# A change to a kernel

A Trainium2 kernel in Tile. Each change is traced through the code before it is run; then its result is given, and at the end why.

## The inputs

From the reference program:

~~~python
D_MODEL = 2048
BATCH = 1
SEQ = 256
DEPTH = 2
GRID_W = 64
CTX_LEN = 256
N_MIXERS = 4
NORM_EPS = 1e-6
POOL_WINDOWS = (2, 4, 8, 16)
POOL_GROUP = D_MODEL // len(POOL_WINDOWS)
NA_HEAD_DIM = 64
NA_HEADS = D_MODEL // NA_HEAD_DIM
NA_KH = 8
NA_KW = 16
ROPE_BASE = 10000.0
SG_CHUNK = 128
SG_WIDTH = D_MODEL
SG_GROUPS = 16
RW_HEAD_DIM = 64
RW_HEADS = D_MODEL // RW_HEAD_DIM
RW_DECAY_LORA = max(32, int(round(1.8 * D_MODEL ** 0.5 / 32)) * 32)
RW_ICLR_LORA = max(32, int(round(1.8 * D_MODEL ** 0.5 / 32)) * 32)
RW_GATE_LORA = max(32, int(round(0.6 * D_MODEL ** 0.8 / 32)) * 32)
RW_GN_EPS = 64e-5
D_FF = 5504
kernel_name = "hybrid_pool_natten_gmlp_rwkv7_dit"
~~~

The reference program's inputs, by name, type and shape:

~~~text
x: float32 [1, 256, 2048]
c: float32 [1, 2048]
ctx: float32 [1, 256, 2048]
c_ctx: float32 [2048]
norm1_g: float32 [2, 2048]
norm2_g: float32 [2, 2048]
w_mod: float32 [2, 2048, 12288]
b_mod: float32 [2, 12288]
ffn_w_gate: float32 [2, 2048, 5504]
ffn_w_up: float32 [2, 2048, 5504]
ffn_conv_w: float32 [2, 3, 5504]
ffn_conv_b: float32 [2, 5504]
ffn_w_down: float32 [2, 5504, 2048]
final_norm_g: float32 [2048]
pool_w: float32 [1, 4, 512, 512]
pool_b: float32 [1, 2048]
pool_scale: float32 [1, 2048]
na_w_qkv: float32 [1, 2048, 6144]
na_rpb: float32 [1, 32, 15, 31]
na_w_o: float32 [1, 2048, 2048]
sg_w_in: float32 [0, 2048, 4096]
sg_b_in: float32 [0, 4096]
sg_norm_g: float32 [0, 2048]
sg_w_s: float32 [0, 16, 128, 128]
sg_b_s: float32 [0, 16, 128]
sg_w_o: float32 [0, 2048, 2048]
rw_mu: float32 [0, 2, 6, 2048]
rw_w_rkv: float32 [0, 3, 2048, 2048]
rw_w0: float32 [0, 2, 2048]
rw_w1: float32 [0, 2, 2048, 96]
rw_w2: float32 [0, 2, 96, 2048]
rw_a0: float32 [0, 2, 2048]
rw_a1: float32 [0, 2, 2048, 96]
rw_a2: float32 [0, 2, 96, 2048]
rw_g1: float32 [0, 2048, 256]
rw_g2: float32 [0, 256, 2048]
rw_k_k: float32 [0, 2048]
rw_k_a: float32 [0, 2048]
rw_r_k: float32 [0, 32, 64]
rw_ln_g: float32 [0, 2048]
rw_ln_b: float32 [0, 2048]
rw_w_o: float32 [0, 2048, 2048]
~~~

## The kernel

This version passes the check below. Parts that the changes do not touch are left out, as marked.

~~~python
from contextlib import ExitStack
import numpy as np
import concourse.bass as bass
import concourse.tile as tile
from concourse import mybir
from concourse.masks import make_identity
from concourse._compat import with_exitstack
F32 = mybir.dt.float32
F32R = mybir.dt.float32r
AF = mybir.ActivationFunctionType
ALU = mybir.AluOpType
AX = mybir.AxisListType
PSUM = bass.MemoryType.PSUM
P = 128
D = 2048
KT = D // P
T = 256
F = 5504
NF = F // P
H = 32
W = 64
EPS = 1e-6
MASKED = -1.0e30
BAND = 160
NK = BAND + T
PAD = 8
POOL_WINDOWS = (2, 4, 8, 16)
NS = 8
NC = 6
LEAD = 18
RATE = 20
PMAX = 30
PACE = 3.5
NRH = 3
GATES = (16, 22)
_VEC = [
# ... lines 37 to 42 left out
_OFF = {}
# ... lines 44 to 47 left out
NVEC = _n
@with_exitstack
def kernel_body(ctx: ExitStack, tc: tile.TileContext, xT, cxT, wmod, wg, wu, wd, wp,
                         wq, wv, wo, vec, cc, rope, inv, strips, out):
    nc = tc.nc
    main = ctx.enter_context(tc.tile_pool(name="main", bufs=1))
    wst = ctx.enter_context(tc.tile_pool(name="wst", bufs=3))
    whp = ctx.enter_context(tc.tile_pool(name="whp", bufs=3))
    ap0 = ctx.enter_context(tc.tile_pool(name="ap0", bufs=1))
    pp = ctx.enter_context(tc.tile_pool(name="pp", bufs=1, space=PSUM))
    nbank = [None]
    def bank(tag, name):
        if tag == "d" and nbank[0] is not None:
            nbank[0] += 1
            if nbank[0] % 4 == 0:
                tag = "m"
        return pp.tile([P, 512], F32, tag=tag, bufs={"gu": 4, "d": 3, "m": 1}[tag], name=name)
    def flat(a):
        return a.rearrange("p s t -> p (s t)")
    vt = main.tile([P, NVEC], F32, name="vt")
    nc.sync.dma_start(vt, vec)
    def V(name):
        a, b = _OFF[name]
        return vt[:, a:b]
    ones = main.tile([P, P], F32, name="ones")
    nc.gpsimd.memset(ones, 1.0)
    minus_half = main.tile([P, 4], F32, name="minus_half")
    nc.gpsimd.memset(minus_half, -0.5)
    ident = main.tile([P, P], F32, name="ident")
    make_identity(nc, ident)
    sc2 = main.tile([P, KT, 2], F32, name="sc2")
    nc.sync.dma_start(sc2, cc)
    nc.scalar.activation(sc2, sc2, AF.Silu)
    hl = main.tile([P, KT, T], F32, name="hl")
# ... lines 82 to 84 left out
    RING = {"wst": 3, "wm": 2, "wa": 1}
    rooms = ["wst"] * 3 + ["wm"] * 2 + ["wa"]
    def lend(ks):
        rooms[:] = [r for r in rooms if r in RING or r in ks] + [k for k in ks if k not in rooms]
    def stage(name):
        r = rooms.pop(0)
        rooms.append(r)
        if r in RING:
            return wst.tile([P, 1024], F32, tag=r, bufs=RING[r], name=name)
        return ap0.tile([P, 1024], F32, tag=f"A{r}", name=name)
    LAST = [None]
    def load(src, cols, name):
        ts = []
        for j in range(0, cols, 1024):
            n = min(1024, cols - j)
            t = stage(f"{name}_{j}")
            LAST[0] = nc.sync.dma_start(t[:, :n], src(j, j + n)).ins
            ts.append((t, n))
        return ts
    def split(ts, name, share=0):
        parts = []
        for j, (t, n) in enumerate(ts):
# ... lines 107 to 109 left out
            hi = pool.tile([P, 1024], F32R, tag="wh", name=f"{name}h{j}")
            lo = pool.tile([P, 1024], F32R, tag="wl", name=f"{name}l{j}")
# ... lines 112 to 118 left out
        return parts
    def ld(src, name, share=0):
        return split(load(lambda a, b: src[:, a:b], 2048, name), name, share)
    modT = {}
    both = (0, 1)
    def by_row(ps, at):
        return ps.rearrange("p (i j c) -> p i c j", i=4, j=4)[:, :, at : at + 2, :]
    def finish_mod(l, ch, mt):
        which, q = divmod(ch, 4)
        mt2 = flat(mt)
        nc.vector.tensor_tensor(mt2, mt2, V(f"bm_{l}")[:, 8 * ch : 8 * ch + 8], op=ALU.add)
        if which in (1, 4):
            nc.vector.scalar_tensor_tensor(mt2, mt2, 1.0, V(f"g{1 if which == 1 else 2}_{l}")[:, 8 * q : 8 * q + 8],
                                           op0=ALU.add, op1=ALU.mult)
        modT[l, ch] = mt
    def mod_pe(chs, sc, pool):
        ps = bank("m", f"mod{chs[0]}")
        for c, ch in enumerate(chs):
            for g in range(4):
# ... lines 138 to 144 left out
                if ch == chs[-1] and g == 3:
                    ev = pool.tile([P, 512], F32, tag="t2", name=f"modev{ch}")
# ... lines 147 to 149 left out
        with tc.high_priority() if ch in (0, 4, 8, 16) else ExitStack():
# ... lines 151 to 153 left out
            for c, ch in enumerate(chs):
                r = main.tile([P, 4, 2], F32, name=f"modT0_{ch}")
                nc.vector.tensor_reduce(out=r, in_=by_row(p2, 2 * c), axis=AX.X, op=ALU.add)
                finish_mod(0, ch, r)
    m0 = main.tile([P, 4, 4, 2], F32, name="modT0")
    for q in range(4):
        modT[0, 20 + q] = m0[:, q]
    m1 = main.tile([P, 24, 4, 2], F32, name="modT1")
    for ch in range(24):
        modT[1, ch] = m1[:, ch]
    def mod_pieces(pool):
        sums = pool.tile([P, 32, 16], F32, name="modr")
# ... lines 166 to 168 left out
        def fold(acc, at, name):
            t = f0.tile([P, 512], F32, tag="t2", name=f"modu_{name}")
            nc.vector.transpose(t, acc)
            ins = nc.vector.tensor_reduce(out=sums[:, at], in_=t.rearrange("p (k r) -> p k r", r=32), axis=AX.X,
                                          op=ALU.add)
            folded[:] = [ins.ins]
        tags = ["wm"] * 2
        def staged(name):
            tags.append(tags.pop(0))
            if tags[-1] == "macc":
                return pool.tile([P, 1024], F32, tag="macc", bufs=1, name=name)
            return wst.tile([P, 1024], F32, tag="wm", bufs=RING["wm"], name=name)
        def sums_of(name):
            return wst.tile([P, 1024], F32, tag="wa", bufs=1, name=name).rearrange("p (s n) -> p s n", s=2)
# ... lines 183 to 216 left out
        def second_gates():
# ... lines 218 to 233 left out
            for k in range(0, KT, 2):
                t = staged(f"back{k}").rearrange("p (k s t) -> p k s t", k=2, s=2)
                nc.sync.dma_start(t, home[k // 4][:, k % 4 : k % 4 + 2])
                for kk in range(2):
                    for s in both:
                        v = (hc if s else hl)[:, k + kk, :]
                        nc.vector.scalar_tensor_tensor(v, v, M(0, 5, k + kk, s), t[:, kk, s, :], op0=ALU.mult, op1=ALU.add)
                yield 1.5
            tags.append("macc")
        def spread(lo, n, c, name):
            with tc.high_priority():
                ps = bank("d", name)
                nc.tensor.matmul(ps[:, : 16 * n], flat(quad), flat(sums[:, lo : lo + n]), start=True, stop=True)
            v = ps[:, : 16 * n].rearrange("p (c s i b) -> p c s i b", s=2 if c == 0 else 1, i=4, b=4)
            for b in range(4):
                own = slice(32 * b, 32 * b + 32)
                for s in both if c == 0 else (0,):
                    q = slice(c, c + (n // 2 if c == 0 else n))
                    nc.vector.tensor_tensor(m1[own, q, :, s], v[own, :, s, :, b], dup[0][own, q, :, s], op=ALU.add)
            s = slice(0, 2 if c == 0 else 1)
            q = m1[:, 4:8, :, s] if c == 0 else m1[:, 16:20, :, s]
            g = dup[1 if c == 0 else 2][:, :, :, s]
            nc.vector.scalar_tensor_tensor(q, q, 1.0, g, op0=ALU.add, op1=ALU.mult)
# ... lines 257 to 261 left out
        yield 0.5
        spread(0, 16, 0, "modt_a")
        spread(16, 16, 8, "modt_b")
        yield 0.5
    def M(l, which, k, s):
        return modT[l, which * 4 + k // 4][:, k % 4, s : s + 1]
    class Norm:
        def __init__(self, streams, pool, name, ends=1):
            self.streams, self.pool, self.name, self.ends = streams, pool, name, ends
            self.n = T * len(streams)
            self.acc = None
            self.last = []
            self.sq = {}
        def add(self, h_of, k, streams=None):
            if k not in self.sq:
                self.sq[k] = self.pool.tile([P, 512], F32, tag="t2", name=f"{self.name}q{k}")
                if k >= KT - self.ends:
                    self.last.append(self.sq[k])
            sq = self.sq[k]
            streams = streams or self.streams
            with self.urgent(k):
                for s in streams:
                    nc.scalar.activation(sq[:, T * s : T * s + T], h_of(s)[:, k, :], AF.Square)
                if self.acc is None:
                    self.acc = sq
                elif k < KT - self.ends:
                    q = slice(T * streams[0], T * streams[-1] + T)
                    nc.vector.tensor_tensor(self.acc[:, q], self.acc[:, q], sq[:, q], op=ALU.add)
        def urgent(self, k):
            return tc.high_priority() if self.ends > 1 and k >= KT - self.ends - 1 else ExitStack()
        def totals(self, js=None):
            js = js or range(self.n // P)
            nj = len(js)
            sqs = [self.acc] + self.last
            na = len(sqs)
            ps = bank("d", f"{self.name}s{js[0]}")
            for i, sq in enumerate(sqs):
                for j, at in enumerate(js):
                    nc.tensor.matmul(ps[:, na * j + i : na * j + i + 1], sq[:, P * at : P * at + P], ones[:, 0:1],
                                     start=True, stop=True)
            v = main.tile([P, 4], F32, name=f"{self.name}v{js[0]}")[:, :nj]
            nc.vector.tensor_reduce(out=v, in_=ps[:, 0 : na * nj].rearrange("p (j a) -> p j a", a=na), axis=AX.X, op=ALU.add)
            nc.vector.tensor_scalar(v, v, 1.0 / D, EPS, op0=ALU.mult, op1=ALU.add)
            return v
        def power(self, v):
            nc.gpsimd.tensor_tensor(v, v, minus_half[:, : v.shape[1]], op=ALU.pow)
        def spread(self, v, js, pb):
            dg = self.pool.tile([P, 512], F32, tag="t2", name=f"{self.name}d{js[0]}")
            for i, j in enumerate(js):
                nc.vector.tensor_scalar(dg[:, P * i : P * i + P], ident, v[:, j : j + 1], None, op0=ALU.mult)
            n = P * len(js)
            nc.tensor.matmul(pb[:, :n], ones, dg[:, :n], start=True, stop=True)
            return pb
        def rstd(self):
            v = self.totals()
            self.power(v)
            return self.spread(v, range(self.n // P), bank("d", f"{self.name}b"))
        def one(self, s):
            with tc.high_priority():
                v = self.totals(range(2 * s, 2 * s + 2))
                self.power(v)
                return self.spread(v, range(2), bank("d", f"{self.name}b{s}"))
    A = {}
    def normalise(l, which, h_of, streams, rstd, pool, ks=range(KT), keep=A):
        for k in ks:
            keep[k] = ap0.tile([P, 2, 2, T], F32R, tag=f"A{k}", name=f"A{k}_{l}_{which}")
        y = None
        for s, k in [(s, k) for s in streams for k in ks] if l else [(s, k) for k in ks for s in streams]:
            a = keep[k]
            if l or s == streams[0]:
                y = pool.tile([P, 2, T], F32, tag="t2", name=f"nrm{l}{which}{k}_{s}")
            if True:
                nc.vector.scalar_tensor_tensor(y[:, s], h_of(s)[:, k, :], M(l, which + 1, k, s),
                                               rstd[s] if type(rstd) is list else rstd[:, T * s : T * s + T],
                                               op0=ALU.mult, op1=ALU.mult)
                hi, lo, v = a[:, 0, s, :], a[:, 1, s, :], y[:, s]
                if l == 1 and s == 0:
                    hi, lo, v = by_column(hi), by_column(lo), v.rearrange("p (r c) -> p r c", c=W)
                nc.scalar.activation(hi, v, AF.Identity, bias=M(l, which, k, s))
                if l == 0 and k % 2 and k < 12:
                    nc.scalar.activation(y[:, s], y[:, s], AF.Identity, bias=M(l, which, k, s))
                    nc.gpsimd.tensor_tensor(a[:, 1, s, :], y[:, s], a[:, 0, s, :].bitcast(F32), op=ALU.subtract)
                    continue
                ins = nc.vector.scalar_tensor_tensor(lo, v, M(l, which, k, s), hi.bitcast(F32),
                                                     op0=ALU.add, op1=ALU.subtract)
            if l == 1 and (s, k) == (0, 1):
                hold[:] = [ins.ins]
    chunks = [list(range(f, min(f + 4, NF))) for f in range(0, NF, 4)]
    v_first = []
    dram = ctx.enter_context(tc.tile_pool(name="dram", bufs=1, space=bass.MemoryType.DRAM))
    band = [[dram.tile([4, P, BAND], F32, name=f"band{q}_{hb}") for hb in range(H // 4)] for q in range(2)]
    def band_pieces():
        for hb in range(H // 4):
            for q in range(2):
                for r in range(4):
                    rows = slice(W * (r % 2) + 32 * q, W * (r % 2) + 32 * q + 32)
                    a = 2 - 2 * (r // 2)
                    src = strips[4 * hb : 4 * hb + 4, rows, :].rearrange("h q (a c) -> h q a c", c=W)
                    dst = band[q][hb].rearrange("h (q r) (a c) -> h q r a c", r=4, a=4)
                    for h in range(4):
                        nc.sync.dma_start(dst[h, :, r], src[h, :, a : a + 4, 24 * q : 24 * q + 40])
                    yield
    moves = band_pieces()
    with ExitStack() as ph0:
        p0 = ph0.enter_context(tc.tile_pool(name="p0", bufs=1, reuse_waits="tile"))
        f0 = ph0.enter_context(tc.tile_pool(name="f0", bufs=6, reuse_waits="tile"))
        hc = p0.tile([P, KT, T], F32, name="hc")
        away = ph0.enter_context(tc.tile_pool(name="away", bufs=1, space=bass.MemoryType.DRAM))
        home = [away.tile([P, 4, 2, T], F32, name=f"home{g}") for g in range(4)]
        def h_of(s):
            return hc if s else hl
        def act_tile(name, dt):
            return f0.tile([P, 2, 512], dt, tag="act", bufs=7, name=name)
        PART = {}
        wsh = p0.tile([P, 2, NS, 2], F32, name="wsh")
        def late(f):
            res = []
            for q in range(2):
                if f < NC:
                    r = PART[f][:, q]
                    nc.gpsimd.tensor_tensor(r, r, late_norm[0], op=ALU.mult)
                else:
                    with ExitStack() as now:
                        if f == NC:
                            now.enter_context(tc.high_priority())
                        r = f0.tile([P, 512], F32, tag="t2", name=f"late{f}_{q}")
                        nc.vector.tensor_tensor(r, HELD[f, q], late_norm[0], op=ALU.mult)
                for s in both:
                    v = r[:, T * s : T * s + T]
                    nc.scalar.activation(v, v, AF.Identity, bias=wsh[:, q, f, s : s + 1])
                res.append(r)
            return res
        def gate0(f, pg, pu):
            g1 = f0.tile([P, 2, T], F32, tag="t2", name=f"g1_{f}")
            nc.scalar.activation(flat(g1), pg, AF.Identity, scale=V("cw1_0")[:, f : f + 1], bias=V("cb_0")[:, f : f + 1])
            pg3 = pg.rearrange("p (s t) -> p s t", s=2)
            nc.vector.scalar_tensor_tensor(g1[:, :, 1:T], pg3[:, :, 0 : T - 1], V("cw0_0")[:, f : f + 1],
# ... lines 399 to 401 left out
            sg = f0.tile([P, 512], F32, tag="t2", name=f"sg_{f}")
            nc.scalar.activation(sg, flat(g1), AF.Silu)
            nc.vector.tensor_tensor(sg, sg, pu, op=ALU.mult)
            if f == NS - 1:
                a = mp.tile([P, 2, 512], F32R, tag="macc", bufs=1, name=f"act_{f}")
# ... lines 407 to 410 left out
            nc.scalar.copy(a[0], sg)
            nc.vector.tensor_tensor(a[1], sg, a[0].bitcast(F32), op=ALU.subtract)
            return a, sg
        acts = {}
        HELD = {}
        late_norm = []
        with ExitStack() as phs:
            st = phs.enter_context(tc.tile_pool(name="st", bufs=2, reuse_waits="tile"))
            sc = st.tile([P, 32 * KT + 30], F32, bufs=1, name="sc")
            nc.gpsimd.memset(sc, 0.0)
            nc.vector.tensor_copy(sc[:, 30:].rearrange("p (k c) -> p k c", c=32)[:, :, 0:2], sc2)
            for g in range(4):
                nc.sync.dma_start(hl[:, 4 * g : 4 * g + 4, :], xT[:, 4 * g : 4 * g + 4, :])
                nc.sync.dma_start(hc[:, 4 * g : 4 * g + 4, :], cxT[:, 4 * g : 4 * g + 4, :])
            n1 = Norm(both, f0, "n1")
            for k in range(KT):
                n1.add(h_of, k)
            pr = n1.rstd()
            rs1 = st.tile([P, 512], F32, bufs=1, name="rs1")
            nc.scalar.copy(rs1, pr)
            n2 = Norm(both, p0, "n2")
            n2.acc = p0.tile([P, 512], F32, name="n2acc")
            nc.gpsimd.memset(n2.acc, 0.0)
            n2.pool = f0
            WP = T + 2 * PAD
            pads = []
            for j in range(2):
                t = st.tile([P, 2, WP], F32, bufs=1, name=f"pad{j}")
# ... lines 439 to 441 left out
            for j in range(2):
                t = st.tile([P, 158], F32, bufs=1, name=f"sh{j}")
                nc.gpsimd.memset(t, 0.0)
                shs.append(t)
            READY = set()
            shifted = []
            added = []
            def shifts(g):
                READY.add(g)
                v = shs[g % 2][:, 30:].rearrange("p (k c) -> p k c", c=32)
                shifted[:] = [nc.vector.tensor_copy(v[:, :, 0:2], modT[0, 12 + g]).ins]
            def mods():
                for g in range(4):
                    for chs in ([g, 4 + g], [8 + g], [16 + g], [12 + g]) if g else ([4], [0], [8], [16], [12]):
                        yield from mod_pe(chs, sc, f0)
                    shifts(g)
            pump0 = mods()
            done = [0]
            def need(n):
                while done[0] < n:
                    next(pump0, None)
                    done[0] += 1
            STEPS = (9, 9, 9, 9, 13, 13, 17, 17)
            def windows(pad, win, name):
                src, w = pad, 1
                while w < win:
                    n = WP - 2 * w + 1
                    if w == 1:
                        dst = st.tile([P, 2, WP], F32, tag="ws", name=name)[:, 0 : pad.shape[1]]
                    nc.vector.tensor_tensor(dst[:, :, :n], src[:, :, :n], src[:, :, w : w + n], op=ALU.add)
                    src, w = dst, 2 * w
                return src, PAD - win // 2
            def pooled(pf, pad, inv_t, win, name):
                src, o = windows(pad, win, name)
                for s in both:
                    nc.gpsimd.tensor_tensor(pf[:, s, :], src[:, s, o : o + T], inv_t, op=ALU.mult)
                nc.vector.tensor_tensor(pf, pf, pad[:, :, PAD : PAD + T], op=ALU.subtract)
            def parts_of(pf, k):
                ph = ap0.tile([P, 2, 2, T], F32R, tag=f"A{k}", name=f"ph{k}")
                nc.scalar.copy(ph[:, 0], pf)
                nc.vector.tensor_tensor(ph[:, 1], pf, ph[:, 0].bitcast(F32), op=ALU.subtract)
                return ph
            def pool_mm(ps, parts, pa, i, m):
                hi, lo = parts[i // 2]
                c = 512 * (i % 2) + P * m
                rh, rl = flat(pa[i][:, 0]), flat(pa[i][:, 1])
                nc.tensor.matmul(ps, hi[:, c : c + P], rh, start=(i == 0), stop=False)
                nc.tensor.matmul(ps, hi[:, c : c + P], rl, start=False, stop=False)
                nc.tensor.matmul(ps, lo[:, c : c + P], rh, start=False, stop=(i == 3))
            def mixer(g):
                win = POOL_WINDOWS[g]
                inv_t = st.tile([P, T], F32, bufs=1, tag="inv", name=f"inv{g}")
                nc.sync.dma_start(inv_t, inv[:, g, :])
                gsc = st.tile([P, 8], F32, bufs=1, name=f"gsc{g}")
                gbi = st.tile([P, 8], F32, bufs=1, name=f"gbi{g}")
                pa = []
                banks = []
                if g == 0:
                    z = ap0.tile([P, 1024], F32, tag="A6", name="z")[:, 0:T]
# ... lines 501 to 506 left out
                    for k in range(4):
                        if k % 2 == 0:
                            room = ap0.tile([P, 2, 2, T], F32, tag=f"A{4 + k // 2}", name=f"pf{k}")
# ... lines 510 to 529 left out
                for i in range(4 if g else 0):
                    k = 4 * g + i
                    pad = pads[k % 2]
                    y = f0.tile([P, 2, T], F32, tag="t2", name=f"py{k}")
# ... lines 534 to 537 left out
                    pf = f0.tile([P, 2, T], F32, tag="t2", name=f"pf{k}")
# ... lines 539 to 543 left out
                nc.vector.tensor_tensor(gsc, modT[0, 8 + g].rearrange("p i s -> p (i s)"), V("ps")[:, 8 * g : 8 * g + 8],
                                        op=ALU.mult)
                nc.vector.tensor_tensor(gbi, gsc, V("pb")[:, 8 * g : 8 * g + 8], op=ALU.mult)
                for m in range(4):
# ... lines 548 to 554 left out
                    y = f0.tile([P, 2, T], F32, tag="t2", name=f"pz{k}")
# ... lines 556 to 569 left out
                for i in range(4):
                    k = 4 * g + i
                    a = ap0.tile([P, 2, 2, T], F32R, tag=f"A{k}", name=f"Ad{k}")
# ... lines 573 to 584 left out
            def early_shifts(g, c, sh, ts):
# ... lines 586 to 597 left out
                if (g, c) == (3, 0):
                    sums[0] = flat(st.tile([P, 2, WP], F32, tag="ws", name="shlast"))[:, 0:512]
                nc.vector.tensor_tensor(sums[0], old, pw, op=ALU.add)
            def partial(g, sh, between):
                step = 0
                c = 0
# ... lines 604 to 671 left out
            BACK = {(2, 31): range(4, 8), (3, 9): range(8, 12), (3, 17): ()}
            for g in range(4):
# ... lines 674 to 677 left out
                F = {}
                rstd = n2.acc
                def between(half):
                    if g or half > 1:
                        with tc.issue_after(first_tile[0]) if (g, half) == (0, 2) else ExitStack():
                            need(min(20 * g + LEAD + RATE * (half + 1) // 32, 20 * g + LEAD + PMAX))
                    if (g, half) == (0, 4):
                        next(first)
                    if (g, half) in BACK:
                        lend(BACK[g, half])
                    if g == 3 and half == NRH:
                        n2.total = n2.totals()
                        n2.power(n2.total)
                    if g == 3 and half == NRH + 1:
                        nc.scalar.copy(rstd, n2.spread(n2.total, range(4), bank("d", "n2b")))
                        late_norm.append(rstd)
                    if todo and done[0] > todo[0] and half >= last[0] + 2:
                        last[0] = half
                        todo.pop(0)
                        next(mix)
                    k = (half - NRH - 1) // 2
                    if g == 3 and 0 <= k < 12 and (half - NRH) % 2:
                        with ExitStack() as behind:
                            for ins in shifted + added[-2:-1]:
                                behind.enter_context(tc.issue_after(ins))
                            normalise(0, 3, h_of, both, rstd, f0, range(k, k + 1), keep=F)
                    e = (half - 14) // 2
                    if g == 3 and half % 2 == 0 and 0 <= e < 8:
                        with tc.issue_after(LAST[0]):
                            nc.sync.dma_start(home[e // 2][:, :, e % 2], h_of(e % 2)[:, 4 * (e // 2) : 4 * (e // 2) + 4, :])
                    if g == 3 and half in GATES:
                        e = GATES.index(half)
                        acts[e], _ = gate0(e, *late(e))
                partial(g, shs[g % 2], between)
                for n in todo:
                    need(n)
# ... lines 714 to 717 left out
        whx = ph0.enter_context(tc.tile_pool(name="whx", bufs=1, reuse_waits="tile"))
        mp = ph0.enter_context(tc.tile_pool(name="mp", bufs=1, reuse_waits="tile"))
        quad = mp.tile([P, 4, 32], F32, name="quad")
# ... lines 721 to 726 left out
        def part():
            cost = next(pieces, 1e9)
            if cost == "scaled":
                scaled[0] = True
            elif cost == "kept":
                kept[0] = unscaled[0] > 0
            else:
                owed[0] -= cost
        def pump():
            rooms[:] = ["wst"] * 3
            owed[0] += PACE
            while owed[0] > 0.0 and not kept[0]:
                part()
        def gu_mm(ps, parts, ks):
            for k in ks:
                hi, lo = parts[k // 8]
                c = P * (k % 8)
                xh, xl = flat(A[k][:, 0]), flat(A[k][:, 1])
                nc.tensor.matmul(ps, hi[:, c : c + P], xh, start=(k == 0), stop=False)
                nc.tensor.matmul(ps, hi[:, c : c + P], xl, start=False, stop=False)
                nc.tensor.matmul(ps, lo[:, c : c + P], xh, start=False, stop=(k == KT - 1))
        def gu0(f):
            res = []
            both_parts = []
            for nm, wsrc in (("g", wg), ("u", wu)):
                parts = ld(wsrc[0, f], f"w{nm}0_{f}")
                if f > NS:
                    pump()
# ... lines 755 to 760 left out
            return res
        n3 = Norm(both, f0, "n3", 2)
        ready = []
        def by_stream(mg, parts, acts):
            n = len(acts)
            for s in both:
                for m in range(4):
                    k = 4 * mg + m
                    ps = bank("d" if s else "gu", f"d0_{s}_{k}")[:, :T]
                    own = slice(T * s, T * s + T)
                    for i in range(n):
                        hi, lo = parts[i // 2]
                        o = 512 * (i % 2) + P * m
                        xh, xl = (x[:, own] for x in acts[i])
                        nc.tensor.matmul(ps, hi[:, o : o + P], xh, start=(i == 0), stop=False)
                        nc.tensor.matmul(ps, hi[:, o : o + P], xl, start=False, stop=False)
                        nc.tensor.matmul(ps, lo[:, o : o + P], xh, start=False, stop=(i == n - 1))
                    with n3.urgent(k):
                        nc.vector.scalar_tensor_tensor(h_of(s)[:, k, :], ps, M(0, 5, k, s), h_of(s)[:, k, :],
                                                       op0=ALU.mult, op1=ALU.add)
                    n3.add(h_of, k, (s,))
                if s == 0:
                    ready.append(n3.one(0))
        def down0(c, fs, acts, after=None):
            n = len(fs)
            last = c == len(chunks) - 1
            while c > 2 and not scaled[0]:
                part()
            for mg in range(4):
                parts = split(load(lambda a, b: wd[0, mg, :, fs[0] + a // 512 : fs[0] + b // 512, :], 512 * n, f"wd0_{c}_{mg}"),
                              f"wd0_{c}_{mg}")
                if c > 0:
                    pump()
                if last and mg == 3:
                    by_stream(mg, parts, acts)
                for m in () if last and mg == 3 else range(4):
                    ps = bank("d", f"d0_{c}_{mg}_{m}")
                    for i in range(n):
                        hi, lo = parts[i // 2]
                        o = 512 * (i % 2) + P * m
                        xh, xl = acts[i]
                        nc.tensor.matmul(ps, hi[:, o : o + P], xh, start=(i == 0), stop=False)
                        nc.tensor.matmul(ps, hi[:, o : o + P], xl, start=False, stop=False)
                        nc.tensor.matmul(ps, lo[:, o : o + P], xh, start=False, stop=(i == n - 1))
                    k = 4 * mg + m
                    if last:
                        with n3.urgent(k):
                            for s in both:
                                nc.vector.scalar_tensor_tensor(h_of(s)[:, k, :], ps[:, T * s : T * s + T], M(0, 5, k, s),
                                                               h_of(s)[:, k, :], op0=ALU.mult, op1=ALU.add)
                        n3.add(h_of, k)
                    else:
                        y = f0.tile([P, 2, T], F32, tag="t2", name=f"dy{c}_{k}") if c else None
                        for s in both:
                            v = ps[:, T * s : T * s + T]
                            if c == 0:
                                nc.scalar.copy(h_of(s)[:, k, :], v)
                                continue
                            if scaled[0]:
                                nc.scalar.activation(y[:, s], v, AF.Copy, scale=M(0, 5, k, s))
                            else:
                                nc.scalar.copy(y[:, s], v)
                            nc.gpsimd.tensor_tensor(h_of(s)[:, k, :], h_of(s)[:, k, :], y[:, s], op=ALU.add)
                if after is not None:
                    after()
            unscaled[0] -= 1
            kept[0] = kept[0] and unscaled[0] > 0
        r6 = late(NC)
        normalise(0, 3, h_of, both, rstd, f0, range(12, KT))
        res = gu0(NS)
        acts[NC], sg = gate0(NC, *r6)
        rest = [e for e in range(NS) if e not in acts]
        def more():
            e = rest.pop(0) if rest else None
            if e is not None:
                acts[e], _ = gate0(e, *late(e))
        while rest and rest[0] < 4:
            more()
        down0(0, chunks[0], [acts[f] for f in chunks[0]], more)
        while rest:
            more()
        acts[NS], sg = gate0(NS, *res)
        for c, fs in enumerate(chunks):
            if c < 2:
                continue
            fs = [f for f in fs if f > NS]
            for f in fs:
                acts[f], sg = gate0(f, *gu0(f))
            down0(c - 1, chunks[c - 1], [acts[f] for f in chunks[c - 1]])
        prev = (len(chunks) - 1, chunks[-1], [acts[f] for f in chunks[-1]])
        down0(*prev)
        for _ in pieces:
            pass
        rooms.extend(["wm"] * 2 + ["wa"])
        extra.clear()
        ready.append(n3.one(1))
        rstd = [r[:, 0:T] for r in ready]
        _values(bank, nc, ld, A, wv, 0, lambda ks: normalise(1, 0, h_of, both, rstd, f0, ks), v_first)
        hold.clear()
    for _ in moves:
        pass
    tail = _attention(tc, ap0, bank, ld, A, M, hl, wq, wv, wo, rope, band, ident, v_first)
    with ExitStack() as ph2:
        f1 = ph2.enter_context(tc.tile_pool(name="f1", bufs=8, reuse_waits="tile"))
        whx = ph2.enter_context(tc.tile_pool(name="whx1", bufs=3, reuse_waits="tile"))
        extra.extend([whx] * 3)
        def h_lat(s):
            return hl
        n4 = Norm((0,), f1, "n4", 2)
        for k in range(KT):
            n4.add(h_lat, k)
        rstd = n4.one(0)
        B = {}
        def norm_b(ks):
            for k in ks:
                a = ap0.tile([P, 2, 2, T], F32R, tag=f"A{k}", name=f"B{k}")[:, 0]
                y = f1.tile([P, 512], F32, tag="t2", name=f"nrmB{k}")[:, 0:T]
                nc.vector.scalar_tensor_tensor(y, hl[:, k, :], M(1, 4, k, 0), rstd[:, 0:T], op0=ALU.mult, op1=ALU.mult)
                nc.scalar.activation(a[:, 0], y, AF.Identity, bias=M(1, 3, k, 0))
                if k % 2:
                    z = f1.tile([P, 512], F32, tag="t2", name=f"nrmBz{k}")[:, 0:T]
                    nc.scalar.activation(z, y, AF.Identity, bias=M(1, 3, k, 0))
                    nc.gpsimd.tensor_tensor(a[:, 1], z, a[:, 0].bitcast(F32), op=ALU.subtract)
                else:
                    ins = nc.vector.scalar_tensor_tensor(a[:, 1], y, M(1, 3, k, 0), a[:, 0].bitcast(F32),
                                                         op0=ALU.add, op1=ALU.subtract)
                B[k] = a
                if k == 9:
                    hold[:] = [ins.ins]
        def gu1(f):
            res = []
            pre = None
            if f == 0:
                pre = [load(lambda a, b: w[1, f][:, a:b], 2048, f"w{nm}1_{f}") for nm, w in (("g", wg), ("u", wu))]
                for q, ts in enumerate(pre):
                    first = split(ts[:1], f"w{q}1_{f}_0")
# ... lines 897 to 899 left out
                norm_b(range(KT))
            elif f == 2:
                hold.clear()
            for q, (nm, wsrc) in enumerate((("g", wg), ("u", wu))):
                parts = pre[q] if pre else ld(wsrc[1, f], f"w{nm}1_{f}", 2 if f % 4 > 1 else 0)
                ps = bank("gu", f"{nm}1_{f}")
                for j, (hi, lo) in enumerate(parts):
# ... lines 907 to 914 left out
        def gate1(f, banks):
            res = []
            for nm, ps in zip("gu", banks):
                e = f1.tile([P, 512], F32, tag="t2", name=f"e{nm}_{f}")[:, 0:T]
# ... lines 919 to 922 left out
            g1 = f1.tile([P, 512], F32, tag="t2", name=f"g1b_{f}")[:, 0:T]
            nc.scalar.activation(g1, pg, AF.Identity, scale=V("cw1_1")[:, f : f + 1], bias=V("cb_1")[:, f : f + 1])
            nc.vector.scalar_tensor_tensor(g1[:, 1:T], pg[:, 0 : T - 1], V("cw0_1")[:, f : f + 1],
                                           g1[:, 1:T], op0=ALU.mult, op1=ALU.add)
            nc.vector.scalar_tensor_tensor(g1[:, 0 : T - 1], pg[:, 1:T], V("cw2_1")[:, f : f + 1],
                                           g1[:, 0 : T - 1], op0=ALU.mult, op1=ALU.add)
            sg = f1.tile([P, 512], F32, tag="t2", name=f"sgb_{f}")[:, 0:T]
            nc.scalar.activation(sg, g1, AF.Silu)
            nc.vector.tensor_tensor(sg, sg, pu, op=ALU.mult)
            a = f1.tile([P, 2, T], F32R, tag="act", bufs=8, name=f"actb_{f}")
            nc.scalar.copy(a[:, 0], sg)
            nc.vector.tensor_tensor(a[:, 1], sg, a[:, 0].bitcast(F32), op=ALU.subtract)
            return a
        def final_gain(k):
            nc.scalar.activation(hl[:, k, :], hl[:, k, :], AF.Copy, scale=V("fg")[:, k : k + 1])
        n5 = Norm((0,), f1, "n5", 2)
        def down1(c, fs, acts, after=None):
            n = len(fs)
            last = c == len(chunks) - 1
            for mg in range(4):
                parts = split(load(lambda a, b: wd[1, mg, :, fs[0] + a // 512 : fs[0] + b // 512, :], 512 * n, f"wd1_{c}_{mg}"),
                              f"wd1_{c}_{mg}")
                for m in range(4):
                    ps = bank("d", f"d1_{c}_{mg}_{m}")
                    for i in range(n):
                        hi, lo = parts[i // 2]
                        o = 512 * (i % 2) + P * m
                        if last:
                            nc.tensor.matmul(ps[:, :T], hi[:, o : o + P], acts[i][:, 0], start=(i == 0), stop=False)
                            nc.tensor.matmul(ps[:, :T], hi[:, o : o + P], acts[i][:, 1], start=False, stop=False)
                            nc.tensor.matmul(ps[:, :T], lo[:, o : o + P], acts[i][:, 0], start=False, stop=(i == n - 1))
                            continue
                        nc.tensor.matmul(ps, hi[:, o : o + P], flat(acts[i]), start=(i == 0), stop=False)
                    for i in range(0 if last else n):
# ... lines 957 to 960 left out
                    if last:
                        with n5.urgent(k):
                            nc.vector.scalar_tensor_tensor(hl[:, k, :], ps[:, :T], M(1, 5, k, 0), hl[:, k, :],
                                                           op0=ALU.mult, op1=ALU.add)
# ... lines 965 to 967 left out
                    else:
                        y = f1.tile([P, 2, T], F32, tag="t2", name=f"dy1_{c}_{k}")
                        nc.scalar.activation(flat(y), ps, AF.Copy, scale=M(1, 5, k, 0))
                        for q in range(2):
                            nc.gpsimd.tensor_tensor(hl[:, k, :], hl[:, k, :], y[:, q], op=ALU.add)
                    if after is not None and 4 * mg + m == 1:
                        after()
        prev = None
        for c, fs in enumerate(chunks):
            acts = []
            def gate(f, banks):
                acts.append(gate1(f, banks))
            for f in fs:
                banks = gu1(f)
                if prev is None or f != fs[-1]:
                    gate(f, banks)
            if prev is not None:
                down1(*prev, lambda: gate(f, banks))
            prev = (c, fs, acts)
        down1(*prev)
        rstd = n5.one(0)
        for k in range(KT - 4, KT):
            final_gain(k)
        rs = f1.tile([P, 2, T], F32, tag="t2", name="rs5")
        nc.scalar.copy(rs[:, 0], rstd[:, 0:T])
        for j, (a, b) in enumerate(((0, 4), (4, 6), (6, 8), (8, 12), (12, 16))):
            v = hl[:, a:b, :]
            if j == 0:
                nc.gpsimd.tensor_tensor(v, v, rs[:, 0:1, :].broadcast_to([P, b - a, T]), op=ALU.mult)
            else:
                nc.vector.tensor_tensor(v, v, rstd[:, 0:T].unsqueeze(1).broadcast_to([P, b - a, T]), op=ALU.mult)
        for a, b in ((4, 6), (6, 8), (8, 12), (0, 4), (12, 16)):
            nc.sync.dma_start(out[:, a:b, :], hl[:, a:b, :])
def by_column(a):
    return a.rearrange("p (c r) -> p r c", r=T // W)
def _values(bank, nc, ld, A, wv, g, before, pv):
    pv.extend(bank("gu", f"v{g}_{i}") for i in range(4))
    for kg in range(4):
        parts = ld(wv[g, kg], f"wv{g}_{kg}")
        if before is not None:
            before(range(4 * kg, 4 * kg + 4))
        for i in range(4):
            for kk in range(4):
                k = 4 * kg + kk
                hi, lo = parts[kk // 2]
                c = 512 * (kk % 2)
                s, o = divmod(i, 2)
                xh = A[k][:, 0, s, P * o : P * o + P]
                xl = A[k][:, 1, s, P * o : P * o + P]
                nc.tensor.matmul(pv[i], xh, hi[:, c : c + 512], start=(k == 0), stop=False)
                nc.tensor.matmul(pv[i], xh, lo[:, c : c + 512], start=False, stop=False)
                nc.tensor.matmul(pv[i], xl, hi[:, c : c + 512], start=False, stop=(k == KT - 1))
def _attention(tc, ap0, bank, ld, A, M, hl, wq, wv, wo, rope, band, ident, v_first):
    nc = tc.nc
    def hi_of(k):
        return A[k][:, 0].rearrange("p s t -> p (s t)")
    def lo_of(k):
        return A[k][:, 1].rearrange("p s t -> p (s t)")
    with ExitStack() as es:
        op = es.enter_context(tc.tile_pool(name="op", bufs=1, reuse_waits="tile"))
        at = es.enter_context(tc.tile_pool(name="at", bufs=2, reuse_waits="tile"))
        rp = op.tile([P, 2, T], F32, name="rp")
        raw = at.tile([P, 2, T], F32, tag="sb", bufs=3, name="rope_rows")
        nc.sync.dma_start(raw, rope)
        for j in range(2):
            nc.gpsimd.tensor_copy(by_column(rp[:, j, :]), raw[:, j, :].rearrange("p (r c) -> p r c", c=W))
        sts = []
        for j in range(2):
            t = op.tile([P, NK], F32, name=f"bias{j}")
            nc.gpsimd.memset(t, 0.0)
            sts.append(t)
        pts = []
        for j in range(2):
            t = op.tile([P, 4, T], F32, name=f"pt{j}")
            nc.gpsimd.memset(t, 0.0)
            pts.append(t)
        qzs = []
        for j in range(2):
            t = op.tile([P, 2, T], F32R, name=f"qz{j}")
            nc.gpsimd.memset(t.bitcast(F32), 0.0)
            qzs.append(t)
        O = {}
        perm = list(range(16, 32)) + list(range(16))
        def rot(x, name):
            sh = at.tile([P, T], F32, tag="rot", bufs=1, name=name)
            nc.vector.stream_shuffle(sh, x, perm)
            nc.gpsimd.tensor_tensor(sh, sh, rp[:, 1, :], op=ALU.mult)
            nc.vector.tensor_tensor(x, x, rp[:, 0, :], op=ALU.mult)
            nc.vector.tensor_tensor(x, x, sh, op=ALU.add)
        def v_group(g):
            if g == 0:
                pv = v_first
            else:
                pv = []
                _values(bank, nc, ld, A, wv, g, None, pv)
            v = at.tile([P, 4, 512], F32, tag="v", name=f"vt{g}")
            for i in range(4):
                nc.scalar.copy(v[:, i, :], pv[i])
            return v
        KEYS = {}
        def kq_tile(m):
            kparts = ld(wq[KT + m], f"wk{m}")
            qparts = ld(wq[m], f"wq{m}")
            ps = bank("gu", f"k{m}")
            for k in range(KT):
# ... lines 1073 to 1079 left out
            kt = at.tile([P, 512], F32, tag="kt", bufs=1, name=f"kt{m}")
            nc.scalar.copy(kt, ps)
            rot(kt[:, :T], f"rk{m}")
            ks = at.tile([P, 2, 512], F32R, tag="ks", name=f"ks{m}")
            for b in range(2):
                own, other = slice(64 * b, 64 * b + 64), slice(64 - 64 * b, 128 - 64 * b)
                nc.scalar.copy(ks[own, b, :], kt[own])
                nc.vector.tensor_tensor(ks[other, b, :], kt[own], ks[own, b, :].bitcast(F32), op=ALU.subtract)
            ps = bank("gu", f"q{m}")
            for j, (hi, lo) in enumerate(qparts):
# ... lines 1090 to 1098 left out
            qt = at.tile([P, T], F32, tag="qt", bufs=1, name=f"qt{m}")
# ... lines 1100 to 1102 left out
            qd = at.tile([P, 2, T], F32R, tag="qd", name=f"qd{m}")
# ... lines 1104 to 1111 left out
        def scores(m, b, r):
# ... lines 1113 to 1115 left out
            rows = at.tile([P, 4, 40], F32, tag="rows", name=f"rows{h}_{r}")
# ... lines 1117 to 1123 left out
            sb = at.tile([P, 512], F32, tag="sb", bufs=3, name=f"sb{h}_{r}")[:, :NK]
            nm = at.tile([P, 1], F32, tag="nm", name=f"nm{h}_{r}")
            nc.vector.tensor_tensor_reduce(
                out=sb, in0=ps[:, :NK], in1=bias, scale=-1.0, scalar=3.0e38, op0=ALU.add, op1=ALU.min, accum_out=nm)
            sm = at.tile([P, 1], F32, tag="sm", name=f"sm{h}_{r}")
# ... lines 1129 to 1132 left out
        def turned(m, b, r, sb, pt):
            pT = bank("d", f"pT{2 * m + b}_{r}")
            for j, c in enumerate((BAND, BAND + P, 32) if r else (0, BAND, BAND + P)):
                nc.tensor.transpose(pT[:, P * j : P * j + P], sb[:, c : c + P], ident)
            nc.vector.tensor_copy(pt[:, r : r + 3, P * r : P * r + P], pT[:, : 3 * P].rearrange("p (j q) -> p j q", j=3))
            if r:
                nc.vector.transpose(pt[96:128, 0, 128:160], sb[0:32, 0:32])
            else:
                nc.vector.transpose(pt[0:32, 3, 96:128], sb[96:128, 128:160])
        def attend(m, v, vc):
            def finish():
                po = bank("d", f"o{m}")
                for j, i, q in ((1, 2, slice(0, T)), (2, 3, slice(0, T)), (0, 0, slice(0, BAND)), (3, 1, slice(T - BAND, T))):
                    for b in range(2):
                        c = vc + 64 * b
                        nc.tensor.matmul(po[64 * b : 64 * b + 64, q], v[:, i, c : c + 64], pts[b][:, j, q],
                                         start=(j == 1), stop=(j == 3), tile_position=(0, 64 * b))
                O[m] = op.tile([P, T], F32, name=f"O{m}")
                nc.scalar.copy(O[m].rearrange("p (r c) -> p r c", c=W), by_column(po[:, :T]))
# ... lines 1152 to 1167 left out
        def step():
            while queue:
                try:
                    next(queue[0])
                    return
                except StopIteration:
                    queue.pop(0)
# ... lines 1175 to 1184 left out
        X = {}
        def x_tile(k):
            a = ap0.tile([P, 2, 2, T], F32R, tag=f"A{k}", name=f"oA{k}")[:, 0]
            nc.scalar.copy(a[:, 0], O[k])
            nc.vector.tensor_tensor(a[:, 1], O[k], a[:, 0].bitcast(F32), op=ALU.subtract)
            X[k] = a
        def o_mm(ps, parts, ks, last=False):
            for k in ks:
                hi, lo = parts[k // 8]
# ... lines 1194 to 1204 left out
        def o_end(ps, m):
            for q in range(1 if m == KT - 1 else 2):
                ins = nc.vector.scalar_tensor_tensor(hl[:, m, :], ps[:, T * q : T * q + T], M(1, 2, m, 0), hl[:, m, :],
                                                     op0=ALU.mult, op1=ALU.add)
            return ins.ins
# ... lines 1210 to 1239 left out
def _cm(v):
    v = np.asarray(v)
    v = v.reshape(v.shape[:-1] + (v.shape[-1] // P, P))
    return np.moveaxis(v, -1, 0)
# ... lines 1244 to 1259 left out
def _strips(rpb):
    col = np.arange(W)
    start = np.clip(col - 8, 0, W - 16)
    ok = (col[None, :] >= start[:, None]) & (col[None, :] < start[:, None] + 16)
    dc = np.clip(col[None, :] - col[:, None], -15, 15) + 15
    dr = np.arange(6)[None, :] + 5 - np.arange(2)[:, None]
    s = rpb[:, dr[:, None, :, None], dc[None, :, None, :]]
    s = np.where(ok[None, None, :, None, :], s, np.float32(MASKED))
    return np.ascontiguousarray(s.reshape(H, P, 6 * W))
def kernel(**inputs):
    import concourse.bacc as _bacc
    from concourse.bass_utils import run_bass_kernel_spmd as _run
    I = {k: np.asarray(v) for k, v in inputs.items()}
# ... lines 1273 to 1275 left out
    def put(name, a):
        s, e = _OFF[name]
        vec[:, s:e] = a.reshape(P, e - s)
    def twice(v):
        return np.repeat(_cm(v).reshape(P, -1, 1), 2, axis=2)
# ... lines 1281 to 1290 left out
    def cols(w):
        n = w.shape[-1] // P
        return asc(w.reshape(KT, P, n, P).transpose(2, 1, 0, 3)).reshape(n, P, KT * P)
    def groups(w):
        n = w.shape[-1] // 512
        return asc(w.reshape(4, 4, P, n, 512).transpose(3, 0, 2, 1, 4)).reshape(n, 4, P, 2048)
# ... lines 1297 to 1306 left out
        "wv": groups(qkv[:, 2 * D :]),
# ... lines 1308 to 1311 left out
    aps = {k: nc.dram_tensor(k, a.shape, mybir.dt.from_np(a.dtype), kind="ExternalInput").ap() for k, a in arrays.items()}
    out = nc.dram_tensor("out", (P, KT, T), F32, kind="ExternalOutput").ap()
# ... lines 1314 to 1319 left out
~~~

## The check

Each version is built for the chip and then run in the instruction-level simulator with its race detector on. The run must end, and the outputs must be finite and agree with the reference within bounds. A version can fail by a data race, a semaphore race, a deadlock, NaN or inf, wrong values, a read of memory that it has not written, or a refusal by the build. The simulator fills memory that was never written with NaN and refuses most reads of bytes that still belong to an earlier tile. Tile gives a tile its slot at its first write; tiles of one tag take their slots in the order in which the code first writes them, while other ready work may be reordered; a deadlock over slots is found when the kernel is built. The race detector takes semaphore waits and drains, with what follows from them, as order. Queue order serves between TensorE's matmuls and transposes, except in the row-tile case below; on another engine it does not order a compute instruction's write after an earlier compute instruction's read, whatever the distance. It also counts as data races, when nothing orders them, two engines on one PSUM bank and 32-partition quadrant, reads included; two matmuls from different row tiles of one tiling mode into one bank and quadrant; and two Pool instructions in which different Q7 cores both read or both write the same 16 partitions, the cores being counted from each operand's start partition. A wait on an engine's compute instruction covers its earlier compute instructions. Most reads of SBUF or PSUM bytes last written under another tensor's name are refused, padding included.

## Change 1, to the kernel above

~~~diff
--- before.py
+++ after.py
@@ -323,27 +323,26 @@
                 return self.spread(v, range(2), bank("d", f"{self.name}b{s}"))
     A = {}
     def normalise(l, which, h_of, streams, rstd, pool, ks=range(KT), keep=A):
-        for k in ks:
+        for k in ks if streams[0] == 0 else ():
             keep[k] = ap0.tile([P, 2, 2, T], F32R, tag=f"A{k}", name=f"A{k}_{l}_{which}")
         y = None
         for s, k in [(s, k) for s in streams for k in ks] if l else [(s, k) for k in ks for s in streams]:
             a = keep[k]
             if l or s == streams[0]:
                 y = pool.tile([P, 2, T], F32, tag="t2", name=f"nrm{l}{which}{k}_{s}")
-            if True:
-                nc.vector.scalar_tensor_tensor(y[:, s], h_of(s)[:, k, :], M(l, which + 1, k, s),
-                                               rstd[s] if type(rstd) is list else rstd[:, T * s : T * s + T],
-                                               op0=ALU.mult, op1=ALU.mult)
-                hi, lo, v = a[:, 0, s, :], a[:, 1, s, :], y[:, s]
-                if l == 1 and s == 0:
-                    hi, lo, v = by_column(hi), by_column(lo), v.rearrange("p (r c) -> p r c", c=W)
-                nc.scalar.activation(hi, v, AF.Identity, bias=M(l, which, k, s))
-                if l == 0 and k % 2 and k < 12:
-                    nc.scalar.activation(y[:, s], y[:, s], AF.Identity, bias=M(l, which, k, s))
-                    nc.gpsimd.tensor_tensor(a[:, 1, s, :], y[:, s], a[:, 0, s, :].bitcast(F32), op=ALU.subtract)
-                    continue
-                ins = nc.vector.scalar_tensor_tensor(lo, v, M(l, which, k, s), hi.bitcast(F32),
-                                                     op0=ALU.add, op1=ALU.subtract)
+            nc.vector.scalar_tensor_tensor(y[:, s], h_of(s)[:, k, :], M(l, which + 1, k, s),
+                                           rstd[s][:, 0:T] if type(rstd) is list else rstd[:, T * s : T * s + T],
+                                           op0=ALU.mult, op1=ALU.mult)
+            hi, lo, v = a[:, 0, s, :], a[:, 1, s, :], y[:, s]
+            if l == 1 and s == 0:
+                hi, lo, v = by_column(hi), by_column(lo), v.rearrange("p (r c) -> p r c", c=W)
+            nc.scalar.activation(hi, v, AF.Identity, bias=M(l, which, k, s))
+            if l == 0 and k % 2 and k < 12:
+                nc.scalar.activation(y[:, s], y[:, s], AF.Identity, bias=M(l, which, k, s))
+                nc.gpsimd.tensor_tensor(a[:, 1, s, :], y[:, s], a[:, 0, s, :].bitcast(F32), op=ALU.subtract)
+                continue
+            ins = nc.vector.scalar_tensor_tensor(lo, v, M(l, which, k, s), hi.bitcast(F32),
+                                                 op0=ALU.add, op1=ALU.subtract)
             if l == 1 and (s, k) == (0, 1):
                 hold[:] = [ins.ins]
     chunks = [list(range(f, min(f + 4, NF))) for f in range(0, NF, 4)]
@@ -774,13 +773,18 @@
                         xh, xl = (x[:, own] for x in acts[i])
                         nc.tensor.matmul(ps, hi[:, o : o + P], xh, start=(i == 0), stop=False)
                         nc.tensor.matmul(ps, hi[:, o : o + P], xl, start=False, stop=False)
-                        nc.tensor.matmul(ps, lo[:, o : o + P], xh, start=False, stop=(i == n - 1))
+                        ins = nc.tensor.matmul(ps, lo[:, o : o + P], xh, start=False, stop=(i == n - 1))
                     with n3.urgent(k):
                         nc.vector.scalar_tensor_tensor(h_of(s)[:, k, :], ps, M(0, 5, k, s), h_of(s)[:, k, :],
                                                        op0=ALU.mult, op1=ALU.add)
                     n3.add(h_of, k, (s,))
+                    if s and m == 2:
+                        with tc.high_priority(), tc.issue_after(ins.ins):
+                            ready.append(n3.spread(v, range(2), bank("d", "n3b0")))
                 if s == 0:
-                    ready.append(n3.one(0))
+                    with tc.high_priority():
+                        v = n3.totals(range(2))
+                        n3.power(v)
         def down0(c, fs, acts, after=None):
             n = len(fs)
             last = c == len(chunks) - 1
@@ -853,9 +857,22 @@
             pass
         rooms.extend(["wm"] * 2 + ["wa"])
         extra.clear()
-        ready.append(n3.one(1))
-        rstd = [r[:, 0:T] for r in ready]
-        _values(bank, nc, ld, A, wv, 0, lambda ks: normalise(1, 0, h_of, both, rstd, f0, ks), v_first)
+        def before(ks):
+            for s in both if ks[0] else (0,):
+                normalise(1, 0, h_of, (s,), ready, f0, ks)
+        def between(i, kk, ins):
+            with tc.high_priority(), tc.issue_after(ins):
+                if (i, kk) == (0, 0):
+                    v = n3.totals(range(2, 4))
+                    n3.power(v)
+                    ready.append(v)
+                elif (i, kk) == (1, 0):
+                    ready.append(n3.spread(ready.pop(), range(2), bank("d", "n3b1")))
+                else:
+                    return
+            if i:
+                normalise(1, 0, h_of, (1,), ready, f0, range(4))
+        _values(bank, nc, ld, A, wv, 0, before, v_first, between)
         hold.clear()
     for _ in moves:
         pass
@@ -1000,7 +1017,7 @@
             nc.sync.dma_start(out[:, a:b, :], hl[:, a:b, :])
 def by_column(a):
     return a.rearrange("p (c r) -> p r c", r=T // W)
-def _values(bank, nc, ld, A, wv, g, before, pv):
+def _values(bank, nc, ld, A, wv, g, before, pv, between=None):
     pv.extend(bank("gu", f"v{g}_{i}") for i in range(4))
     for kg in range(4):
         parts = ld(wv[g, kg], f"wv{g}_{kg}")
@@ -1016,7 +1033,9 @@
                 xl = A[k][:, 1, s, P * o : P * o + P]
                 nc.tensor.matmul(pv[i], xh, hi[:, c : c + 512], start=(k == 0), stop=False)
                 nc.tensor.matmul(pv[i], xh, lo[:, c : c + 512], start=False, stop=False)
-                nc.tensor.matmul(pv[i], xl, hi[:, c : c + 512], start=False, stop=(k == KT - 1))
+                ins = nc.tensor.matmul(pv[i], xl, hi[:, c : c + 512], start=False, stop=(k == KT - 1))
+                if between is not None and kg == 0:
+                    between(i, kk, ins.ins)
 def _attention(tc, ap0, bank, ld, A, M, hl, wq, wv, wo, rope, band, ident, v_first):
     nc = tc.nc
     def hi_of(k):
~~~

### Trace

1. The hunks, in order.
- Hunk 1, `normalise`: the `A{k}` tiles are allocated only when `streams[0] == 0`; the body is dedented; `rstd[s]` becomes `rstd[s][:, 0:T]`.
- Hunk 2, `by_stream`: `n3.one(0)` is split. `totals` and `power` stay after stream 0; `spread` moves to stream 1, m == 2, into `bank("d", "n3b0")`. Touches PSUM tag "d" (3 slots) and f0 tag "t2" (6 slots).
- Hunk 3: `n3.one(1)` is split into `between(0,0)` (totals, power) and `between(1,0)` (spread into "n3b1", then normalise of stream 1, k 0..3). `before` normalises per stream.
- Hunks 4 and 5: `_values` calls `between(i, kk, ins.ins)` when kg == 0.

2. Hunk 1. The layer-0 callers pass `both`, so `streams[0] == 0` and the tiles are allocated as before. In layer 1, kg = 1 calls `(0,)` first, creating A4..A7, then `(1,)`, which reuses `keep[k]`. Each `ready[s]` is `pb`, shape [128, 512], of which `spread` writes `pb[:, :n]` with n = 128·2 = 256 = T. The slice `[:, 0:T]` reads exactly the written columns. `ready` is a list, so the list branch is taken.

3. Are the stream-1 halves of A0..A3 written before being read? In `_values`, `s, o = divmod(i, 2)`: i = 0, 1 read s = 0, and i = 2, 3 read s = 1. `before(range(0,4))` writes stream 0 only. At (0,0), `i` is 0, so no normalise follows. At (1,0) `normalise(1, 0, h_of, (1,), ready, f0, range(4))` writes `a[:, 0, 1, :]` and `a[:, 1, 1, :]` for k 0..3, before i = 2 is traced. The matmuls at i = 1, kk 1..3 read only the s = 0 bytes. The other 14 pairs hit `return`.

4. Contents of `ready`. After `by_stream`: [pb0]. After (0,0): [pb0, v]; nothing normalises here. At (1,0) `ready.pop()` is evaluated first and yields v, giving [pb0, pb1]. `spread(v, range(2), ...)` uses `v[:, j:j+1]` for j = 0, 1 of a [128, 2] view. In `by_stream`, `v` is set at the end of s = 0 and still bound when s = 1, m = 2.

5. Do the totals see the right data? `totals(range(2))` runs after s = 0 with `sqs = [acc, sq14, sq15]` and reads columns 0..255, written by `add(h_of, k, (0,))` for k 12..15. `totals(range(2, 4))` reads columns 256..511 after all of s = 1, into `ps[:, 0:6]`, every column written by a `start=True, stop=True` matmul. Names `n3v0` and `n3v2` are those of `one(0)` and `one(1)`. The values match the old sequence.

6. Slots of tag "d". The setter of `nbank[0]` is not among the printed lines, so first take plain "d" with 3 slots. Old order: n3s0, n3b0, d0_1_12..15, n3s2, n3b1. New order: n3s0, d0_1_12, d0_1_13, d0_1_14, n3b0, d0_1_15, n3s2, n3b1. n3b0 lives until normalise of stream 0, k = 15; n3b1 until stream 1, k = 15. Live count at each first write: n3s0 is released by its `tensor_reduce`; 12, 13, 14 fill the slots; n3b0 takes the slot of 12, whose reader needs only its own matmuls; 15 takes that of 13; n3s2 that of 14; n3b1 that of 15 or n3s2. At most two long-lived tiles exist at once, which leaves one of the three slots for a transient. Does strict rotation matter? n3b1 is three places after n3b0 counting 15, n3s2, n3b1, so a fixed modulo ring would ask for n3b0's slot. Slots come from the free pool at first write, so n3b1 takes a freed one. If `nbank` diverts every fourth request to "m", the count of requests is unchanged at eight, but the diverted tile differs. A long-lived n3b in "m" would block only a later "m" request, and none is made in `_values` apart from these; requests four apart in the new list (n3s0/n3b0, 12/15, 13/n3s2, 14/n3b1) always put a transient tile first.

7. The "gu" slots. `pv` takes four tiles, whose predecessors d0_0_12..15 are released in s = 0. The `pv` groups now have n3s2 and n3b1 matmuls issued between their members. The Trainium skill, "PSUM — Partial Sum Buffer", states that `first_mm` clears the written-bits of the bank holding the output only. Those matmuls go to "d" tiles, other banks than `pv[0]` and `pv[1]`, so the open sums survive. Likewise the n3b0 matmul falls after `stop` of d0_1_14, in its own tile.

8. Can `issue_after` close a cycle? It adds an edge only for instructions on TensorE, the engine of `ins`, and always towards an earlier-traced matmul. At (0,0): `ins` needs A0 stream 0, which needs pb0, M(1,0/1,0,0), `hl`, and `parts` of wv. None depends on n3s2. At (1,0): `ins` needs the same A0 and nothing from n3b1. In `by_stream`, `ins` is the last matmul of d0_1_14, which does not need n3b0. `ins` in `between` is already `ins.ins`, matching the form used by `issue_after(LAST[0])`. `hold` is set at (s, k) = (0, 1) as before; its consumer sits in the lines of `split` that are left out.

9. Slots of "t2" (6). Long-lived: `acc` (sq0), sq14, sq15, now held until totals at (0,0), later than before. New write order: sq12..15, n3d0, nrm k0..3 of stream 0, n3d0 again for stream 1, nrm of stream 1. sq12 is released after its stream-1 add at m = 0 and sq13 at m = 1, both before the `dg` at m = 2. At that point acc, sq14, sq15 and `dg` make four. The four y tiles of stream 0 have three free slots; y3 waits for y0, whose readers are the activation and the subtract into A0. A0's slot needs the layer-0 A0 released, whose readers are the `gu_mm` matmuls, long traced. No y of stream 0 waits on the totals at (0,0), so acc, sq14 and sq15 are freed once the totals matmuls behind `ins` at (0,0) have finished, and the second `dg` finds room. The repeated name `n3d0` also occurred in `one(0)` and `one(1)`, each tile written before its matmul reads it.

10. PSUM bank conflicts. pb0 and pb1 are read by VectorE only in `normalise`, after the TensorE write that Tile orders by a wait. Separate live tiles hold separate banks. The GpSimd `power` touches SBUF only, partitions from 0 on all operands.

11. Weighing. No fault was found. The riskiest new point is the first write of n3b1 while n3b0 stays live, closed by the release of d0_1_15 and n3s2 at their VectorE readers; next is the stream-1 read of A0..A3, closed by `if i: normalise(1, 0, h_of, (1,), ready, f0, range(4))`. A residual risk is a build-time slot deadlock through unseen lines. The version is expected to pass.

Verdict before the run: it passes the check (chance of passing: 82 in 100).

### Result

The version passed the check.

## Why change 1 passed

A near version read memory that it had not written, or went out of bounds:

~~~text
RuntimeError: Attempt to read data for sbuf tensor A1_1_0_13181 (id: 1810) accessed memory that's potentially conflicting with
  - A1_1_0_13130 (line 327, id: 1800)
~~~

From that version to this one:

~~~diff
--- before.py
+++ after.py
@@ -324,5 +324,5 @@
     A = {}
     def normalise(l, which, h_of, streams, rstd, pool, ks=range(KT), keep=A):
-        for k in ks:
+        for k in ks if streams[0] == 0 else ():
             keep[k] = ap0.tile([P, 2, 2, T], F32R, tag=f"A{k}", name=f"A{k}_{l}_{which}")
         y = None
~~~

The deciding rule comes from the check: most reads of SBUF or PSUM bytes last written under another tensor's name are refused. The change splits the layer-1 normalisation into one call per stream, `normalise(1, 0, h_of, (s,), ready, f0, ks)`, while each `A{k}` tile of shape `[P, 2, 2, T]` holds both streams. The line `for k in ks if streams[0] == 0 else ():` lets the `(1,)` call fill the tile that the `(0,)` call made.

The near version kept `for k in ks:`, so the `(1,)` call inside `between(1, 0, ...)` allocated fresh A0..A3 under the same tags and names and wrote only their stream-1 halves. The next matmul, i = 1, kk = 1, reads `A[1][:, 0, 0, 128:256]`, the stream-0 half. Under the new tile those bytes were never written; they still belong to the earlier one. The message fits: `A1_1_0_13181` (id 1810) against the earlier `A1_1_0_13130` (id 1800). It names A1, not A0, because the A0 read at (1, 0) is traced before the reallocation. The message names no instruction, so this reader is likely rather than certain. The original kernel had the unguarded loop too, protected by passing `both` in a single call. On a chip the stale bytes might still hold stream 0 (not run).

The trace in hindsight. Steps 2 and 3 decided it: the `(1,)` call reuses `keep[k]`, and the stream-1 halves of A0..A3 are written before i = 2 reads them. Step 6 is right that its four pairs, four requests apart, each put a transient tile first: n3b0 (fifth) or n3b1 (eighth) may be diverted to "m", but no later "m" request of its list follows it. Its count of eight is unproved: `for _ in pieces: pass` stands between n3b0 and n3s2, and a piece left until then may also call `bank("d", name)`. Step 6 rested on the left-out setter of `nbank[0]`, and step 8 on the left-out consumer of `hold`. The pass settles the slot doubts on "d", "m" and "t2": the build found no deadlock. Step 11 ranked the stream-1 read of A0..A3 second; the near version failed on one of these tiles, but at its stream-0 half.

To carry over. When a call that both allocates a tile and fills all of it is split into one call per part, check that only the first call allocates, and that each later read finds its part written under that same tile.
